# Two-layer conditioned transformer with three attention branches and a gated feed-forward

A Trainium2 kernel in raw Bass, and a series of changes to it. Each change is traced through the code, then its result is given.

Two layers run as one stream. Weight slabs come from HBM through a three-slot ring; the Scalar engine makes each slab's `w_hi`, the Vector engine its `w_lo`, and the Tensor engine multiplies in three passes. Beyond eight prologue tiles, the modulation columns `mod` come from tiles that the Pool queue loads into three `ada_raw` places in the order of `ADA_SEQ`; each `ada_next()` on the Vector engine waits for one tile and sums its products with `cond`. Norms, projections, sixteen heads of three kinds, a gated merge and a feed-forward follow in each layer. Semaphores with a count per layer order the engines, and `ada_used` counts the summed tiles, eight of them from the prologue.

## The inputs

The reference program's inputs, by name, type and shape:

~~~text
x: float32 [1, 256, 1024]
c: float32 [1, 1024]
w_ada: float32 [2, 1024, 6144]
b_ada: float32 [2, 6144]
norm1: float32 [2, 1024]
w_in: float32 [2, 1024, 6224]
g_cq: float32 [2, 768]
w_uq: float32 [2, 768, 768]
g_ckv: float32 [2, 256]
w_ukv: float32 [2, 256, 1024]
qn_mla: float32 [2, 96]
kn_mla: float32 [2, 96]
qn_moba: float32 [2, 64]
kn_moba: float32 [2, 64]
qn_dsa: float32 [2, 64]
kn_dsa: float32 [2, 64]
w_br_a: float32 [2, 512, 1024]
w_br_b: float32 [2, 256, 1024]
w_br_c: float32 [2, 256, 1024]
w_out: float32 [2, 1024, 1024]
norm2: float32 [2, 1024]
w_gu: float32 [2, 1024, 5632]
w_down: float32 [2, 2816, 1024]
~~~

## The kernel

This version passes the check below. Parts that the changes do not touch are left out, as marked.

~~~python
from contextlib import ExitStack
import numpy as np
import concourse.bass as bass
from concourse import mybir
F32 = mybir.dt.float32
F32R = mybir.dt.float32r
ALU = mybir.AluOpType
ACT = mybir.ActivationFunctionType
AX_X = mybir.AxisListType.X
P = 128
D = 1024
T = 256
DEPTH = 2
KT = D // P
TT = T // P
HD = 64
EPS = 1e-6
ROPE_THETA = 10000.0
A_HEADS, A_NOPE, A_ROPE, A_QK, A_V = 8, 64, 32, 96, 64
Q_RANK, KV_RANK = 768, 256
B_HEADS = C_HEADS = 4
IDX_HEADS, IDX_DIM = 16, 32
N_KEEP = min(256, T // 4)
D_FF = -(-8 * D // (3 * 256)) * 256
C_CKV = Q_RANK
C_KR = C_CKV + KV_RANK
C_B = C_KR + A_ROPE
C_C = C_B + 3 * B_HEADS * HD
C_IQ = C_C + 3 * C_HEADS * HD
C_IK = C_IQ + IDX_HEADS * IDX_DIM
C_IW = C_IK + IDX_DIM
C_G = C_IW + IDX_HEADS
C_BV = C_B + 2 * B_HEADS * HD
C_CV = C_C + 2 * C_HEADS * HD
RING = 3
SLAB = 2048
PA, PB = 2048, C_G - 2048
CB = PB // 3
FG = D_FF // 256
S_A = 0
S_B = S_A + KT
S_GATE0 = S_B + KT
S_UQ = S_GATE0 + 2
S_UKV = S_UQ + 3
S_GATE1 = S_UKV + 1
S_BR = S_GATE1 + 10
S_OUT = S_BR + 4
S_FF = S_OUT + 4
S_DOWN0 = S_FF + 4
S_PAIR = S_DOWN0 + 1
NS = S_PAIR + 3 * (FG - 2) + 1
NEG = -1.0e30
TAKEN = -3.0e38
IDX_SCALE = float((IDX_DIM * IDX_HEADS) ** -0.5)
SLOPES = [2.0 ** (-8.0 * (i + 1) / (B_HEADS + C_HEADS)) for i in range(B_HEADS + C_HEADS)]
R_N1, R_N2, R_GQ, R_GKV = 48, 56, 64, 70
ROWS = 72
SH1, SC1, G1, SH2, SC2, G2 = (KT * j for j in range(6))
ADA = [(SH1 + c, SC1 + c) for c in range(KT)] + [(G1 + c, G1 + c + 1) for c in range(0, KT, 2)] \
    + [(SH2 + c, SC2 + c) for c in range(KT)] + [(G2 + c, G2 + c + 1) for c in range(0, KT, 2)]
A_P, A_B, A_W, A_F = 0, 8, 12, 20
N_ADA = len(ADA)
ADA_SEQ = []
for _l in range(DEPTH):
    _tiles = [(_l, A_B + i) for i in range(12)]
    ADA_SEQ += [(*_tiles[i], i % 3) for i in range(6)] + [(*_tiles[i], i % 2) for i in range(6, 12)]
    _tiles = [(_l, A_F + i) for i in range(4)] + ([(_l + 1, A_P + i) for i in range(8)] if _l + 1 < DEPTH else [])
    ADA_SEQ += [(*t, i % 3) for i, t in enumerate(_tiles)]
K_ID = 0
K_CM = K_ID + P
K_ND = K_CM + P + T
K_COS = K_ND + P + T
K_SIN = K_COS + TT * A_ROPE
K_FAC = K_SIN + TT * A_ROPE
K_ALL = K_FAC + 2 * TT * 2 * B_HEADS
N_GAIN = 2 * A_QK + 4 * HD
def constants():
    t = np.zeros((P, K_ALL), np.float32)
    t[:, K_ID:K_ID + P] = np.eye(P)
    for tok in range(TT):
        q = tok * P + np.arange(P)[:, None]
# ... lines 82 to 91 left out
        for kind in range(2):
            for h in range(B_HEADS):
                t[:, K_FAC + kind * 16 + tok * 8 + h] = HD ** -0.5 / SLOPES[2 * h + kind]
                t[:, K_FAC + kind * 16 + tok * 8 + 4 + h] = 1.0
    return t
class Event:
    def __init__(self, sem, per_layer):
        self.sem, self.per_layer = sem, per_layer
    def at(self, l, n):
        return l * self.per_layer + n
class Chain:
    def __init__(self, eng, event):
        self.eng, self.event, self.n = eng, event, 0
    def __call__(self, ins):
        ins.then_inc(self.event.sem, 1)
        self.n += 1
        self.eng.wait_ge(self.event.sem, self.n)
def slab_words(s):
    if S_B <= s < S_GATE0:
        return PB
    return 2 * Q_RANK if S_UQ <= s < S_UKV else SLAB
def gate_slab_no(g):
    return S_GATE0 + g if g < 2 else S_GATE1 + g - 2
def gate_bank(g):
    return 7 - g if g < 2 else g % 3 if g < 6 else g % 2
def gu_slab(i, kg):
    return S_PAIR + 3 * (i - 2) + kg
def down_slab(i):
    return S_DOWN0 if i == 0 else S_PAIR + 3 * (i - 1) + 2 if i < FG - 1 else NS - 1
HEADS = [("b", h) for h in range(B_HEADS)] + [("a", h) for h in range(A_HEADS)] + [("c", h) for h in range(C_HEADS)]
NH = len(HEADS)
def head_slope(kind, h):
    return 1.0 if kind == "a" else SLOPES[2 * h + (kind == "c")]
BR_BANKS = ((4, 6, 2), (0, 2, 4))
PAIR_Y = [4, 5, 0, 1, 2, 3, 6, 7]
GATE_STEPS = [1, 3, 5, 8, 10, 12, 15, 18]
GATE_AT = {GATE_STEPS[2 * i + 1]: 8 + i for i in range(4)}
NORM_BANKS = ((6, 7), (2, 3))
def build(nc, x, c, ada, slabs, vec, gain_rows, const, out):
    with ExitStack() as ctx:
        def sb(name, shape, dt=F32):
            return ctx.enter_context(nc.sbuf_tensor(name, shape, dt))
        def event(name, per_layer):
            return Event(ctx.enter_context(nc.semaphore(name)), per_layer)
# ... lines 136 to 202 left out
        def merged(hf):
            return proj[:, hf, 0:1024]
        def gate(g):
            if g < 6:
                at = [C_IQ, 1024, C_C][g // 2]
                return proj[:, g % 2, at:at + 512]
            return own[:, (g - 6) * 512:(g - 5) * 512]
        bank = [ctx.enter_context(nc.psum_tensor(f"bank{i}", [P, 512], F32)) for i in range(8)]
# ... lines 211 to 302 left out
        def _(sp):
            def load(l, s):
                n = l * NS + s
                if n >= RING:
                    sp.wait_ge(lo_ready.sem, n - RING + 1)
                w = slab_words(s)
                sp.dma_start(raw[:, n % RING, 0:w], slabs[l, s, :, 0:w]).then_inc(raw_in[n % RING].sem, 16)
            def load_ada_pro(k):
                if k == 7:
                    sp.wait_ge(coef_done.sem, 1)
                sp.dma_start(ada_pro[k % 7], ada[0, A_P + k]).then_inc(apro_in[k].sem, 16)
            sp.dma_start(cond[0:1, :], c.unsqueeze(0)).then_inc(cond_in.sem, 16)
            for m in range(2):
                sp.dma_start(x_t[:, 4 * m:4 * m + 4, :].rearrange("p a t -> p (a t)"),
                             x[:, 4 * T * m:4 * T * (m + 1)]).then_inc(x_in[m].sem, 16)
            load_ada_pro(0)
            load(0, 0)
# ... lines 320 to 327 left out
            for l in range(DEPTH):
                for s in range(KT if l == 0 else 0, NS):
                    if s == S_B:
                        if l:
# ... lines 332 to 338 left out
            sp.wait_ge(out_stored.sem, 16 * KT // 2)
        @block.gpsimd
        def _(pool):
            nc.gpsimd.memset(eps, EPS).then_inc(zeros_ok.sem, 1)
            nc.gpsimd.memset(ones_row, 1.0).then_inc(ones_ok.sem, 1)
            nc.gpsimd.memset(ones[:], 1.0).then_inc(ones_ok.sem, 1)
            nc.gpsimd.memset(kz_t[:], 0.0).then_inc(zeros_ok.sem, 1)
            nc.gpsimd.memset(ikz[:], 0.0).then_inc(zeros_ok.sem, 1)
            def load_ada(n):
                l, tile, place = ADA_SEQ[n]
                before = [i for i in range(n) if ADA_SEQ[i][2] == place]
                pool.wait_ge(ada_used.sem, KT + (before[-1] + 1 if before else 0))
                pool.dma_start(ada_raw[place], ada[l, tile]).then_inc(ada_in[place].sem, 16)
            n = 0
            for l in range(DEPTH):
                for _ in range(10):
                    load_ada(n)
                    n += 1
                pool.wait_ge(scored.sem, scored.at(l, B_HEADS + A_HEADS))
                for _ in range(2):
                    load_ada(n)
                    n += 1
                pool.wait_ge(pv_done.sem, pv_done.at(l, NH))
                for _ in range(12 if l + 1 < DEPTH else 4):
                    load_ada(n)
                    n += 1
        @block.tensor
        def _(pe):
            pe.wait_ge(ones_ok.sem, 1)
            pe.wait_ge(cond_in.sem, 16)
            for m in range(2):
                last = nc.tensor.matmul(bank[m][:, :], ones_row, cond[0:1, 512 * m:512 * (m + 1)], start=True, stop=True)
            last.then_inc(cond_row.sem, 1)
            def busy(n):
                for _ in range(n):
                    nc.tensor.matmul(bank[2][:, 0:T], kz_t[:, 0, 0:P], kz_t[:, 0, :], start=True, stop=True)
            pe.wait_ge(zeros_ok.sem, 2)
            busy(5)
            pe.wait_ge(ones_ok.sem, 2)
            def slab(l, s):
                pe.wait_ge(lo_ready.sem, lo_ready.at(l, s + 1))
                return (l * NS + s) % RING
            def passes(b_out, st_hi, st_lo, mv_hi, mv_lo, start, stop):
                nc.tensor.matmul(b_out, st_hi, mv_hi, start=start, stop=False, skip_group_check=True)
                nc.tensor.matmul(b_out, st_hi, mv_lo, start=False, stop=False, skip_group_check=True)
                return nc.tensor.matmul(b_out, st_lo, mv_hi, start=False, stop=stop, skip_group_check=True)
            def channel_tile(slot, o, col, offs, act_hi, act_lo, opens, first, final):
                for n, off in enumerate(offs):
                    last = passes(o, w_hi[:, slot, off + col:off + col + P], w_lo[:, slot, off + col:off + col + P],
                                  act_hi[n], act_lo[n], first and opens and n == 0, final and n == len(offs) - 1)
                return last
            def channel_slab(slot, tiles, first, final):
                for o, col, offs, act_hi, act_lo, opens in tiles:
                    last = channel_tile(slot, o, col, offs, act_hi, act_lo, opens, first, final)
                return last
            def norm_sum(l, which, p):
                if l == 0 and which == 0 and p < 2:
                    pe.wait_ge(sqv_done.sem, p + 1)
                else:
                    pe.wait_ge(sq_done.sem, sq_done.at(l, 4 * which + p - 1))
                b = bank[NORM_BANKS[which][0]]
                for kk in range(2):
                    for t in range(TT):
                        at = kk * T + t * P
                        last = nc.tensor.matmul(b[:, t:t + 1], norm_sq[p][:, at:at + P], ones[:, 0:1],
                                                start=(p == 0 and kk == 0 and t == 0), stop=(p == 3 and kk == 1),
                                                skip_group_check=True)
                if p == 3:
                    last.then_inc(ss_done.sem, 1)
            def norm_spread(l, which):
                pe.wait_ge(rs_done.sem, rs_done.at(l, which + 1))
                for t in range(TT):
                    last = nc.tensor.transpose(bank[NORM_BANKS[which][1]][:, t * P:(t + 1) * P], rs_rep[:, t, :], ident)
                last.then_inc(rs_tp.sem, 1)
            def gate_slab(l, g, tiles=(0, 1)):
                s = gate_slab_no(g)
                slot = slab(l, s)
                if g >= 5:
                    pe.wait_ge(gate_out.sem, gate_out.at(l, g - 2 if g < 8 else g - 1))
                hi, lo = [h_hi[:, k, :] for k in range(KT)], [h_lo[:, k, :] for k in range(KT)]
                last = channel_slab(slot, [(bank[gate_bank(g)][:, m * T:(m + 1) * T], m * P,
# ... lines 420 to 436 left out
            for l in range(DEPTH):
# ... lines 438 to 557 left out
                def scores(n):
# ... lines 559 to 567 left out
                    nc.tensor.matmul(b[:, 0:P], q[:, 0:P], k[:, 0:P], start=True, stop=True)
                    nc.tensor.matmul(b[:, P:P + T], q[:, P:T], k[:, :], start=True, stop=True).then_inc(scored.sem, 1)
                def turn_p(n):
                    pe.wait_ge(p_ready.sem, p_ready.at(l, n + 1))
                    if n >= 2:
                        pe.wait_ge(pt_out.sem, pt_out.at(l, n - 1))
                    for j in range(3):
                        last = nc.tensor.transpose(bank[6 + n % 2][:, j * P:(j + 1) * P],
                                                   p_sb[n % 4][:, j * P:(j + 1) * P], ident)
                    last.then_inc(p_tp.sem, 1)
# ... lines 578 to 601 left out
                for hf in range(2):
                    banks = BR_BANKS[hf]
                    def branch(slot, b0, base, k0, n_k):
                        hi, lo = [y_hi[:, k0 + k, :] for k in range(n_k)], [y_lo[:, k0 + k, :] for k in range(n_k)]
                        return channel_slab(slot, [(bank[b0 + m // 2][:, (m % 2) * T:(m % 2 + 1) * T], m * P,
                                                    [base + 512 * k for k in range(n_k)], hi, lo, m % 2 == 0)
                                                   for m in range(4)], True, True)
                    s = S_BR + 2 * hf
                    pe.wait_ge(y_lo_done.sem, y_lo_done.at(l, (B_HEADS + A_HEADS) // 2))
                    if hf:
                        pe.wait_ge(gate_out.sem, gate_out.at(l, 12))
# ... lines 613 to 651 left out
                def gate_up_tiles(slot, k, i):
                    for e in range(2):
                        for m in range(2):
                            col = 1024 * (k % 2) + 512 * i + 256 * e + m * P
                            last = passes(bank[4 + 2 * i + e][:, m * T:(m + 1) * T], w_hi[:, slot, col:col + P],
                                          w_lo[:, slot, col:col + P], h_hi[:, k, :], h_lo[:, k, :],
                                          k == 0 and m == 0, k == KT - 1)
                    return last
# ... lines 660 to 700 left out
        def _(act):
# ... lines 702 to 704 left out
            def table(func):
                link(nc.scalar.activation(small[:, 7:8], eps, func))
            def hi(l, s):
                n, w = l * NS + s, slab_words(s)
                act.wait_ge(raw_in[n % RING].sem, 16 * (n // RING + 1))
                if n >= RING:
                    act.wait_ge(slab_used.sem, n - RING + 1)
                nc.scalar.activation(w_hi[:, n % RING, 0:w], raw[:, n % RING, 0:w], ACT.Copy).then_inc(hi_ready.sem, 1)
            def norm_squares(l, which):
                for p in range(4):
# ... lines 715 to 720 left out
                    else:
                        act.wait_ge(x_in[1].sem, 16)
                    nc.scalar.activation(norm_sq[p], x_t[:, 2 * p:2 * p + 2, :].rearrange("p a t -> p (a t)"),
                                         ACT.Square).then_inc(sq_done.sem, 1)
            def norm_std(l, which):
                act.wait_ge(ss_done.sem, ss_done.at(l, which + 1))
                nc.scalar.activation(std_t, bank[NORM_BANKS[which][0]][:, 0:TT], ACT.Sqrt, bias=eps, scale=1.0 / D)\
                    .then_inc(std_done.sem, 1)
            def norm_scaled(l, which, k):
                act.wait_ge(xr_done.sem, xr_done.at(l, 4 * which + k // 2 + 1))
                if k >= 4:
                    act.wait_ge(hlo_done.sem, hlo_done.at(l, KT * which + k - 3))
                at = (SH2 if which else SH1) + k
                nc.scalar.activation(norm_h[k % 4], norm_x[k % 4], ACT.Identity, bias=mod[:, l, at:at + 1],
                                     scale=coef[:, l, 8 * which + k:8 * which + k + 1]).then_inc(hs_done.sem, 1)
            def norm_hi(l, which, k):
                act.wait_ge(hs_done.sem, hs_done.at(l, KT * which + k + 1))
                nc.scalar.activation(h_hi[:, k, :], norm_h[k % 4], ACT.Copy).then_inc(hhi_done.sem, 1)
            def norm_tiles(l, which):
                norm_scaled(l, which, 0)
                for k in range(KT):
                    if k == 0:
                        norm_hi(l, which, 0)
                        norm_scaled(l, which, 1)
                        continue
                    if k + 1 < KT:
                        norm_scaled(l, which, k + 1)
                    norm_hi(l, which, k)
            def gate_act(l, g):
                s = gate_slab_no(g)
                act.wait_ge(slab_used.sem, slab_used.at(l, s + 1))
                nc.scalar.activation(gate(g), bank[gate_bank(g)][:, :], ACT.Tanh, scale=0.5).then_inc(gate_out.sem, 1)
            def pass_a_out(l, n):
                if n < 7:
                    act.wait_ge(pa_done.sem, pa_done.at(l, n + 1))
                else:
                    act.wait_ge(slab_used.sem, slab_used.at(l, S_A + KT))
                at = PB + 512 * (n % 4)
                nc.scalar.activation(proj[:, n // 4, at:at + 512], bank[n][:, :], ACT.Copy).then_inc(chunk_out.sem, 1)
            def pass_b_out(l, n):
                if n < 5:
                    act.wait_ge(pb_done.sem, pb_done.at(l, n + 1))
                else:
                    act.wait_ge(slab_used.sem, slab_used.at(l, S_B + KT))
                at = CB * (n % 3)
                nc.scalar.activation(proj[:, n // 3, at:at + CB], bank[n][:, 0:CB], ACT.Copy).then_inc(chunk_out.sem, 1)
            for l in range(DEPTH):
                if l == 0:
# ... lines 769 to 778 left out
                    for k in range(KT):
# ... lines 780 to 782 left out
                        if k + 1 < KT:
                            hi(0, S_A + k + 1)
                else:
                    norm_std(l, 0)
                    norm_tiles(l, 0)
# ... lines 788 to 794 left out
                hi(l, S_B + 3)
                hi(l, S_B + 4)
                act.wait_ge(iq_tp.sem, iq_tp.at(l, 1))
                for j in range(2):
                    nc.scalar.activation(iq_t[:, 2 * j:2 * j + 2, :].rearrange("p a t -> p (a t)"), bank[6 + j][:, :],
                                         ACT.Copy).then_inc(iqt_done.sem, 1)
                hi(l, S_B + 5)
                hi(l, S_B + 6)
                hi(l, S_B + 7)
                hi(l, S_GATE0)
                hi(l, S_GATE0 + 1)
                for n in range(6):
                    pass_b_out(l, n)
                hi(l, S_UQ)
                act.wait_ge(chunk_out.sem, chunk_out.at(l, 14))
                act.wait_ge(ada_used.sem, KT + (24 if l else 0) + 6)
                for m, (c0, n) in enumerate(((0, Q_RANK), (Q_RANK, KV_RANK))):
                    for t in range(TT):
                        if m:
                            act.wait_ge(cq_ss.sem, cq_ss.at(l, t + 1))
                        nc.scalar.activation(acc[:, 1536 + Q_RANK * (t % 2):1536 + Q_RANK * (t % 2) + n],
                                             proj[:, t, c0:c0 + n], ACT.Square,
                                             accum_out=ssc[:, 2 * m + t:2 * m + t + 1]).then_inc(cq_ss.sem, 1)
                act.wait_ge(cq_tp.sem, cq_tp.at(l, 1))
                for k in range(KT):
                    nc.scalar.activation(y_hi[:, k, :], bank[k // 2][:, (k % 2) * T:(k % 2 + 1) * T], ACT.Copy,
                                         scale=cols[:, l, R_GQ + k:R_GQ + k + 1]).then_inc(cq_hi.sem, 1)
                gate_act(l, 0)
                hi(l, S_UQ + 1)
                def pair_squares(kind, base):
                    nc.scalar.activation(acc[:, 0:1024].rearrange("p (t n) -> p t n", t=TT),
                                         proj[:, :, base:base + 512], ACT.Square).then_inc(psq_done.sem, 1)
# ... lines 827 to 869 left out
                act.wait_ge(mss_done.sem, mss_done.at(l, 1))
                nc.scalar.activation(acc[:, 0:1024].rearrange("p (t h d) -> p t h d", t=TT, h=A_HEADS), k_nope,
                                     ACT.Square).then_inc(msq_done.sem, 1)
                nc.scalar.activation(ss16, ss16, ACT.Sqrt, bias=eps, scale=1.0 / A_QK).then_inc(mstd_done.sem, 1)
# ... lines 874 to 933 left out
                def silu_glu(i):
                    par = i % 2
                    if i == 0:
                        act.wait_ge(gu_first.sem, gu_first.at(l, 1))
                    else:
                        act.wait_ge(slab_used.sem, slab_used.at(l, (S_FF + 3 if i == 1 else gu_slab(i, 1)) + 1))
                    nc.scalar.activation(silu_g[par], bank[4 + 2 * par][:, :], ACT.Silu).then_inc(silu_done.sem, 1)
                    act.wait_ge(glu_done.sem, glu_done.at(l, i + 1))
                    nc.scalar.activation(glu_hi[par], glu[par], ACT.Copy).then_inc(glu_hi_done.sem, 1)
# ... lines 943 to 962 left out
        def _(dve):
            link = Chain(dve, dve_chain)
            for p in range(2):
                if p == 0:
                    dve.wait_ge(x_in[0].sem, 16)
                xs = x_t[:, 2 * p:2 * p + 2, :].rearrange("p a t -> p (a t)")
                nc.vector.tensor_tensor(norm_sq[p], xs, xs, ALU.mult).then_inc(sqv_done.sem, 1)
# ... lines 970 to 972 left out
            def lo(l, s):
                n, w = l * NS + s, slab_words(s)
                dve.wait_ge(hi_ready.sem, n + 1)
                nc.vector.tensor_tensor(w_lo[:, n % RING, 0:w], raw[:, n % RING, 0:w], w_hi[:, n % RING, 0:w],
                                        ALU.subtract).then_inc(lo_ready.sem, 1)
            def ada_sum(place, l, tile):
                for e, col in enumerate(ADA[tile]):
                    w = place[:, D * e:D * (e + 1)]
                    ins = nc.vector.tensor_tensor_reduce(w, w, cond[:], 1.0, cols[:, l, col:col + 1], ALU.mult, ALU.add,
                                                         mod[:, l, col:col + 1])
                ins.then_inc(ada_used.sem, 1)
            state = {"ada": 0}
            def ada_next(count=1):
                for _ in range(count):
                    n = state["ada"]
                    l, tile, place = ADA_SEQ[n]
                    dve.wait_ge(ada_in[place].sem, 16 * sum(t[2] == place for t in ADA_SEQ[:n + 1]))
                    ada_sum(ada_raw[place], l, tile)
                    state["ada"] = n + 1
            def scale_coef(l, which, k0, n):
                dve.wait_ge(ada_used.sem, KT + state["ada"] if l or which else k0 + 1)
                at, row = (SC2, R_N2) if which else (SC1, R_N1)
                link(nc.vector.scalar_tensor_tensor(out=coef[:, l, 8 * which + k0:8 * which + k0 + n],
                                                    in0=mod[:, l, at + k0:at + k0 + n], scalar=1.0,
                                                    in1=cols[:, l, row + k0:row + k0 + n], op0=ALU.add, op1=ALU.mult))
            def norm_rs(l, which):
                dve.wait_ge(std_done.sem, std_done.at(l, which + 1))
                link(nc.vector.reciprocal(rs_t, std_t))
                nc.vector.tensor_copy(rs_rep, rs_t.unsqueeze(2).to_broadcast([P, TT, P])).then_inc(rs_done.sem, 1)
                dve.wait_ge(rs_tp.sem, rs_tp.at(l, which + 1))
                nc.vector.tensor_copy(rstd[:], bank[NORM_BANKS[which][1]][:, 0:T]).then_inc(rstd_done.sem, 1)
                dve.wait_ge(rstd_done.sem, rstd_done.at(l, which + 1))
            def norm_by_token(l, which, p):
                if p >= 2:
                    dve.wait_ge(hs_done.sem, hs_done.at(l, KT * which + 2 * p - 2))
                nc.vector.tensor_tensor(proj[:, 1, 2048 + 2 * T * (p % 2):2048 + 2 * T * (p % 2 + 1)]
                                        .rearrange("p (a t) -> p a t", a=2), x_t[:, 2 * p:2 * p + 2, :],
                                        rstd[:, :].unsqueeze(1).to_broadcast([P, 2, T]), ALU.mult)\
                    .then_inc(xr_done.sem, 1)
            def norm_lo(l, which, k):
                dve.wait_ge(hhi_done.sem, hhi_done.at(l, KT * which + k + 1))
                nc.vector.tensor_tensor(h_lo[:, k, :], norm_h[k % 4], h_hi[:, k, :], ALU.subtract)\
                    .then_inc(hlo_done.sem, 1)
            def norm_tiles(l, which):
                norm_by_token(l, which, 0)
                norm_by_token(l, which, 1)
                for k in range(KT):
                    norm_lo(l, which, k)
                    if k % 2 and k < 4:
                        norm_by_token(l, which, 2 + k // 2)
            dve.wait_ge(x_in[1].sem, 16)
            for l in range(DEPTH):
                if l == 0:
                    for k in range(KT):
                        dve.wait_ge(apro_in[k].sem, 16)
                        ada_sum(ada_pro[k % 7], 0, A_P + k)
                        scale_coef(0, 0, k, 1)
                        dve.sem_inc(coef_done.sem, 1)
                        if k == 0:
                            norm_rs(0, 0)
                            norm_by_token(0, 0, 0)
                            norm_by_token(0, 0, 1)
                        lo(0, S_A + k)
                        norm_lo(0, 0, k)
                        if k in (1, 3):
                            norm_by_token(0, 0, 2 + k // 2)
                else:
                    norm_rs(l, 0)
                    norm_tiles(l, 0)
                    for k in range(2, KT):
                        lo(l, S_A + k)
                lo(l, S_B)
                ada_next()
                lo(l, S_B + 1)
                ada_next()
                dve.wait_ge(chunk_out.sem, chunk_out.at(l, 8))
                for t in range(TT):
                    nc.vector.tensor_copy(ik_rep[:, t, :].rearrange("p (r d) -> p r d", r=4),
                                          proj[:, t, C_IK:C_IK + IDX_DIM].unsqueeze(1).to_broadcast([P, 4, IDX_DIM]))\
                        .then_inc(ikrep_done.sem, 1)
                lo(l, S_B + 2)
                ada_next()
                lo(l, S_B + 3)
                ada_next()
                lo(l, S_B + 4)
                lo(l, S_B + 5)
                ada_next()
                lo(l, S_B + 6)
                lo(l, S_B + 7)
                ada_next()
                dve.wait_ge(ik_tp.sem, ik_tp.at(l, 1))
                for r in range(4):
                    q = slice(32 * r, 32 * r + 32)
                    nc.vector.tensor_copy(ikz[q, r, :], bank[6][q, 0:T]).then_inc(ikz_done.sem, 1)
                lo(l, S_GATE0)
                ada_next()
                lo(l, S_GATE0 + 1)
                ada_next()
                lo(l, S_UQ)
                for k in range(KT):
                    dve.wait_ge(cq_hi.sem, cq_hi.at(l, 2 * (k // 2) + 2))
                    nc.vector.scalar_tensor_tensor(out=y_lo[:, k, :], in0=bank[k // 2][:, (k % 2) * T:(k % 2 + 1) * T],
                                                   scalar=cols[:, l, R_GQ + k:R_GQ + k + 1], in1=y_hi[:, k, :],
                                                   op0=ALU.mult, op1=ALU.subtract).then_inc(cq_lo.sem, 1)
                lo(l, S_UQ + 1)
                ada_next()
                def pair_sums(kind, ss):
                    dve.wait_ge(psq_done.sem, psq_done.at(l, kind + 1))
                    nc.vector.tensor_reduce(ss, acc[:, 0:1024].rearrange("p (m d) -> p m d", d=HD), AX_X, ALU.add)\
                        .then_inc(pss_done.sem, 1)
                pair_sums(0, ss16)
                dve.wait_ge(cq_std.sem, cq_std.at(l, 2))
                nc.vector.reciprocal(ssc, ssc).then_inc(cq_rstd.sem, 1)
                dve.wait_ge(gains_in.sem, gains_in.at(l, 16))
                dve.wait_ge(konst_in.sem, 16)
                kr = proj[:, :, C_KR:C_KR + A_ROPE]
                half = A_ROPE // 2
                cos = konst[:, K_COS:K_COS + TT * A_ROPE].rearrange("p (t d) -> p t d", t=TT)
                sin = konst[:, K_SIN:K_SIN + TT * A_ROPE].rearrange("p (t d) -> p t d", t=TT)
                link(nc.vector.tensor_tensor(krw, kr, kr, ALU.mult))
                link(nc.vector.tensor_reduce(krss, krw, AX_X, ALU.add))
                link(nc.vector.tensor_tensor(kr, kr, gains[:, A_QK + A_NOPE:2 * A_QK].unsqueeze(1)
                                             .to_broadcast([P, TT, A_ROPE]), ALU.mult))
                nc.vector.tensor_tensor(krr, kr, cos, ALU.mult)
                nc.vector.tensor_tensor(krw[:, :, 0:half], kr[:, :, half:], sin[:, :, 0:half], ALU.mult)
                link(nc.vector.tensor_tensor(krw[:, :, half:], kr[:, :, 0:half], sin[:, :, half:], ALU.mult))
                link(nc.vector.tensor_tensor(krr, krr, krw, ALU.add))
                dve.sem_inc(kr_done.sem, 1)
                lo(l, S_UQ + 2)
                ada_next()
                pair_sums(1, ss16b)
                def pair_norm(kind, base, ss, g0, fac):
                    dve.wait_ge(pstd_done.sem, pstd_done.at(l, kind + 1))
                    v = proj[:, :, base:base + 512].rearrange("p t (g d) -> p t g d", d=HD)
                    link(nc.vector.reciprocal(ss, ss))
                    link(nc.vector.tensor_tensor(ss, ss, konst[:, fac:fac + 16], ALU.mult))
                    for m in range(2):
                        gm = gains[:, g0 + HD * m:g0 + HD * (m + 1)].unsqueeze(1).unsqueeze(1)\
                            .to_broadcast([P, TT, 4, HD])
                        ins = nc.vector.tensor_tensor(v[:, :, 4 * m:4 * m + 4, :], v[:, :, 4 * m:4 * m + 4, :], gm,
                                                      ALU.mult)
                    link(ins)
                    nc.vector.tensor_tensor(v, v, ss.rearrange("p (t g) -> p t g", t=TT).unsqueeze(3)
                                            .to_broadcast([P, TT, 8, HD]), ALU.mult).then_inc(pn_done.sem, 1)
                pair_norm(0, C_C, ss16, 2 * A_QK + 2 * HD, K_FAC + 16)
                lo(l, S_UKV)
                for h in range(IDX_HEADS):
                    dve.wait_ge(relu_done.sem, relu_done.at(l, h + 1))
                    if h:
                        dve.wait_ge(idx_acc.sem, idx_acc.at(l, 2 * h))
                    for t, (c0, c1) in enumerate(((0, P), (P, P + T))):
                        wt = proj[:, t, C_IW + h:C_IW + h + 1]
                        if h == 0:
                            ins = nc.vector.tensor_scalar(score[:, c0:c1], relu_b[h % 4][:, c0:c1], wt, None, ALU.mult)
                        else:
                            ins = nc.vector.scalar_tensor_tensor(out=score[:, c0:c1], in0=relu_b[h % 4][:, c0:c1],
                                                                 scalar=wt, in1=score[:, c0:c1], op0=ALU.mult,
# ... lines 1130 to 1139 left out
                def top_keys(t, rounds):
                    v = score[:, 0:P] if t == 0 else score[:, P:P + T]
                    for _ in range(rounds):
                        link(nc.vector.max(top8, v))
                        link(nc.vector.match_replace(v, top8, v, TAKEN))
                def k_rows(kind):
                    dve.wait_ge(pair_tp.sem, pair_tp.at(l, kind + 1))
                    for e in range(2):
                        q = slice(HD * e, HD * (e + 1))
                        nc.vector.tensor_copy(kz_t[q, 4 * kind + e:4 * kind + 4:2, :],
                                              bank[5 + 2 * kind][q, :].rearrange("p (a t) -> p a t", a=2))\
                            .then_inc(kz_out.sem, 1)
# ... lines 1152 to 1157 left out
                qv = q_a.rearrange("p (m d) -> p m d", d=A_QK)
                q4 = q_a.rearrange("p (t h d) -> p t h d", t=TT, h=A_HEADS)
                link(nc.vector.tensor_tensor(qv, qv, gains[:, 0:A_QK].unsqueeze(1).to_broadcast([P, 16, A_QK]), ALU.mult))
                rot = q4[:, :, :, A_NOPE:A_QK]
                ra = acc[:, 1536:2048].rearrange("p (t h d) -> p t h d", t=TT, h=A_HEADS)
                rb = acc[:, 2048:2560].rearrange("p (t h d) -> p t h d", t=TT, h=A_HEADS)
                nc.vector.tensor_tensor(ra, rot, cos.unsqueeze(2).to_broadcast([P, TT, A_HEADS, A_ROPE]), ALU.mult)
                nc.vector.tensor_tensor(rb[:, :, :, 0:half], rot[:, :, :, half:], sin[:, :, 0:half].unsqueeze(2)
                                        .to_broadcast([P, TT, A_HEADS, half]), ALU.mult)
                link(nc.vector.tensor_tensor(rb[:, :, :, half:], rot[:, :, :, 0:half], sin[:, :, half:].unsqueeze(2)
                                             .to_broadcast([P, TT, A_HEADS, half]), ALU.mult))
                link(nc.vector.tensor_tensor(rot, ra, rb, ALU.add))
                dve.wait_ge(msq_done.sem, msq_done.at(l, 2))
                link(nc.vector.tensor_reduce(ss16b, acc[:, 0:1024].rearrange("p (m d) -> p m d", d=A_NOPE), AX_X,
                                             ALU.add))
                sb3 = ss16b.rearrange("p (t h) -> p t h", t=TT)
                nc.vector.tensor_tensor(sb3, sb3, krss.unsqueeze(2).to_broadcast([P, TT, A_HEADS]), ALU.add)\
                    .then_inc(mss_done.sem, 1)
                lo(l, S_GATE1 + 3)
# ... lines 1177 to 1179 left out
                nc.vector.tensor_tensor(qv, qv, ss16.unsqueeze(2).to_broadcast([P, 16, A_QK]), ALU.mult)\
                    .then_inc(mqk_done.sem, 1)
                kv = k_a.rearrange("p (t h d) -> p t h d", t=TT, h=A_HEADS)
                link(nc.vector.tensor_tensor(kv[:, :, :, 0:A_NOPE], k_nope, gains[:, A_QK:A_QK + A_NOPE].unsqueeze(1)
                                             .unsqueeze(1).to_broadcast([P, TT, A_HEADS, A_NOPE]), ALU.mult))
                dve.wait_ge(mstd_done.sem, mstd_done.at(l, 2))
                link(nc.vector.reciprocal(ss16b, ss16b))
                nc.vector.tensor_tensor(kv[:, :, :, 0:A_NOPE], kv[:, :, :, 0:A_NOPE],
                                        sb3.unsqueeze(3).to_broadcast([P, TT, A_HEADS, A_NOPE]), ALU.mult)
                nc.vector.tensor_tensor(kv[:, :, :, A_NOPE:], krr.unsqueeze(2).to_broadcast([P, TT, A_HEADS, A_ROPE]),
                                        sb3.unsqueeze(3).to_broadcast([P, TT, A_HEADS, A_ROPE]), ALU.mult)\
                    .then_inc(mqk_done.sem, 1)
                for g in range(4, 7):
                    lo(l, S_GATE1 + g)
                for kind in range(2):
                    dve.wait_ge(mla_tp.sem, mla_tp.at(l, kind + 1))
                    for b in range(2, 4):
                        m = A_HEADS * kind + 2 * b
                        nc.vector.tensor_copy(qk_t[0:A_QK, m:m + 2, :].rearrange("p a t -> p (a t)"),
                                              bank[4 + b][0:A_QK, :]).then_inc(mla_out_d.sem, 1)
                    if kind == 0:
                        lo(l, S_GATE1 + 7)
                def scores_max(n):
                    kind, h = HEADS[n]
                    mask = {"a": causal, "b": neg_dist, "c": sel_nd[:]}[kind]
                    slope = head_slope(kind, h)
                    dve.wait_ge(scored.sem, scored.at(l, n + 1))
                    if n >= 4:
                        dve.wait_ge(p_tp.sem, p_tp.at(l, n - 3))
                    for t, (c0, c1) in enumerate(((0, P), (P, P + T))):
                        nc.vector.tensor_tensor_reduce(p_sb[n % 4][:, c0:c1], bank[4 + n % 2][:, c0:c1], mask[:, c0:c1],
                                                       1.0, NEG, ALU.add, ALU.max, rowmax[n % 2][:, t:t + 1])\
# ... lines 1212 to 1215 left out
                def normalize(n):
                    dve.wait_ge(exped.sem, exped.at(l, 2 * n + 2))
                    link(nc.vector.reciprocal(rinv[n % 2], rowsum[n % 2]))
                    for t, (c0, c1) in enumerate(((0, P), (P, P + T))):
                        ins = nc.vector.tensor_scalar(p_sb[n % 4][:, c0:c1], p_sb[n % 4][:, c0:c1],
                                                      rinv[n % 2][:, t:t + 1], None, ALU.mult)
                    ins.then_inc(p_ready.sem, 1)
                for n in range(NH + 5):
                    if n < NH:
                        scores_max(n)
                    if 1 <= n <= NH:
                        normalize(n - 1)
                    if 5 <= n < NH + 4 and n % 2:
                        pair = (n - 5) // 2
                        dve.wait_ge(y_hi_done.sem, y_hi_done.at(l, pair + 1))
                        nc.vector.tensor_tensor(y_lo[:, PAIR_Y[pair], :], bank[2 + pair % 2][:, 0:T],
                                                y_hi[:, PAIR_Y[pair], :], ALU.subtract).then_inc(y_lo_done.sem, 1)
                    if n - 2 in GATE_AT:
                        lo(l, gate_slab_no(GATE_AT[n - 2]) + 2)
                    for step in range(2 * n, 2 * n + 2) if n < 5 else range(n + 5, n + 6):
                        if step < 16:
                            top_keys(step // 8, 1)
                    if n == 11:
                        link(nc.vector.tensor_scalar(score[:], score[:], TAKEN / 2, NEG, ALU.is_ge, ALU.mult))
                        link(nc.vector.tensor_tensor(sel_nd[:], score[:], neg_dist, ALU.add))
                    if n in (15, 17):
                        ada_next()
                for hf in range(2):
                    banks = BR_BANKS[hf]
                    for m in range(2):
                        lo(l, S_BR + 2 + 2 * hf + m)
                    dve.wait_ge(slab_used.sem, slab_used.at(l, S_BR + 2 * hf + 1))
                    for q in range(2):
                        nc.vector.scalar_tensor_tensor(out=merged(hf)[:, 512 * q:512 * (q + 1)], in0=gate(2 * hf + q),
                                                       scalar=1.0, in1=bank[banks[0] + q][:, :], op0=ALU.add,
                                                       op1=ALU.mult).then_inc(m_first.sem, 1)
                    dve.wait_ge(m_first.sem, m_first.at(l, 2 * hf + 2))
                    dve.wait_ge(slab_used.sem, slab_used.at(l, S_BR + 2 * hf + 2))
                    for q in range(2):
                        g = 2 * hf + q
                        m_ = merged(hf)[:, 512 * q:512 * (q + 1)]
# ... lines 1257 to 1296 left out
                def ada_step(i):
                    if l == 0:
                        ada_next(2 if i == 5 else 1)
                    elif 2 <= i < 6:
                        ada_next()
                lo(l, S_FF + 2)
                lo(l, S_FF + 3)
# ... lines 1304 to 1332 left out
def k_rows_of(w, k0, k):
    return w[k0 * P:(k0 + k) * P].reshape(k, P, -1).transpose(1, 0, 2)
def lay_slabs(w_in, w_uq, w_ukv, w_br_a, w_br_b, w_br_c, w_out, w_gu, w_down):
    t = np.zeros((NS, P, SLAB), np.float32)
    def put(s, a):
        a = a.reshape(P, -1)
        t[s, :, :a.shape[1]] = a
# ... lines 1340 to 1353 left out
    def gu(k0, k, i):
        a = k_rows_of(w_gu, k0, k).reshape(P, k, 2, D_FF)
        return a[:, :, :, 256 * i:256 * (i + 1)]
# ... lines 1357 to 1364 left out
def lay_vectors(b_ada, norm1, norm2, g_cq, g_ckv):
    rows = np.concatenate([a.reshape(DEPTH, -1, P) for a in (b_ada, norm1, norm2, g_cq, g_ckv)], 1)
    return np.ascontiguousarray(rows.transpose(2, 0, 1)).reshape(P, DEPTH * ROWS)
def lay_ada(w_ada):
    t = np.empty((DEPTH, N_ADA, P, 2, D), np.float32)
    for n, cols in enumerate(ADA):
        for e, col in enumerate(cols):
            t[:, n, :, e, :] = w_ada[:, :, col * P:(col + 1) * P].transpose(0, 2, 1)
    return t.reshape(DEPTH, N_ADA, P, 2 * D)
_SLABS = ["w_in", "w_uq", "w_ukv", "w_br_a", "w_br_b", "w_br_c", "w_out", "w_gu", "w_down"]
_GAINS = ["qn_mla", "kn_mla", "qn_moba", "kn_moba", "qn_dsa", "kn_dsa"]
def kernel(**inputs):
# ... lines 1377 to 1389 left out
    args = [nc.dram_tensor(n, v.shape, mybir.dt.from_np(v.dtype), kind="ExternalInput").ap() for n, v in arrays.items()]
    out = nc.dram_tensor("out_0_dram", (P, KT * T), F32, kind="ExternalOutput").ap()
# ... lines 1392 to 1396 left out
~~~

## The check

Each version is built for the chip and then run in the instruction-level simulator with its race detector on. The run must end, and the outputs must be finite and agree with the reference within bounds. A version can fail by a data race (a PSUM bank conflict among them), a semaphore race, a deadlock, NaN or inf, wrong values, a read of memory that it has not written, or a refusal by the build. The simulator fills memory that was never written with NaN and refuses most reads of bytes that still belong to an earlier tile.

## Change 1, to the kernel above

~~~diff
--- before.py
+++ after.py
@@ -1020,7 +1020,6 @@
                     norm_lo(l, which, k)
                     if k % 2 and k < 4:
                         norm_by_token(l, which, 2 + k // 2)
-            dve.wait_ge(x_in[1].sem, 16)
             for l in range(DEPTH):
                 if l == 0:
                     for k in range(KT):
~~~

The change removes the Vector engine's only printed wait on `x_in[1]`, which stood just before the layer loop. Two things are to be checked: whether `std_done`, awaited in `norm_rs`, orders `norm_by_token`'s reads of the second half of `x_t` behind that load, and whether no Vector instruction ahead of `norm_rs` touches that half.

`norm_by_token` reads `x_t[:, 2 * p:2 * p + 2, :]`, so p = 2 and 3 need blocks 4 to 7, which the load with m = 1 writes and `x_in[1]` counts. All these calls follow `norm_rs(0, 0)`, which opens on `std_done` at 1. `norm_std` raises it behind `ss_done` at 1, and the Tensor engine raises that on the last matmul of `norm_sum` with p = 3, behind `sq_done` at 2. The Squares counted there stand behind Scalar's own `act.wait_ge(x_in[1].sem, 16)`. The Trainium skill, page "DMA: Bandwidth & Descriptors", states that the full 16 means all data has landed. Every link is a semaphore wait, so `std_done` carries the load's completion to the Vector engine.

Ahead of `norm_rs`, the two `tensor_tensor` products with p = 0 and 1 read blocks 0 to 3, behind `x_in[0]`. For k = 0, `ada_sum` works on `ada_pro`, `cond`, `cols` and `mod`, and `scale_coef` on `mod`, `cols` and `coef`. These touch the first half of `x_t` or none of it, so the removed wait ordered nothing that `std_done` does not.

Verdict: it passes the check.

Result: the version passed the check.

## Change 2, to the kernel above

~~~diff
--- before.py
+++ after.py
@@ -63,7 +63,7 @@
 ADA_SEQ = []
 for _l in range(DEPTH):
     _tiles = [(_l, A_B + i) for i in range(12)]
-    ADA_SEQ += [(*_tiles[i], i % 3) for i in range(6)] + [(*_tiles[i], i % 2) for i in range(6, 12)]
+    ADA_SEQ += [(*t, i % 2 if _l == 0 and i >= 6 else i % 3) for i, t in enumerate(_tiles)]
     _tiles = [(_l, A_F + i) for i in range(4)] + ([(_l + 1, A_P + i) for i in range(8)] if _l + 1 < DEPTH else [])
     ADA_SEQ += [(*t, i % 3) for i, t in enumerate(_tiles)]
 K_ID = 0
~~~

The change spreads the second layer's tiles 6 to 11 over three `ada_raw` places instead of two and leaves every load, wait and `ada_next` where it was. Two things are to be checked: whether `load_ada`'s waits for tiles 8 and 11 keep `ada_raw[2]` apart from other users of its bytes, and whether the `ada_used` count before the Squares into `acc` covers every earlier use of that place.

Tile 8 of layer 1 is `ADA_SEQ` entry 32 and now has place 2. Entry 29, tile 5, held that place before, so `load_ada` waits for `ada_used` at `KT + 30`. Tile 11 waits for entry 32, `KT + 33`, and for `scored`. The `ada_used` counts name earlier tiles only, and tile 8 is among the ten loads that Pool issues with no other wait.

Before the Squares into `acc`, Scalar waits at `act.wait_ge(ada_used.sem, KT + (24 if l else 0) + 6)`, which in layer 1 is `KT + 30` as well. This wait parts `acc` from the place inside it, and six tiles are enough while tiles 6 to 11 stay in places 0 and 1.

Now the sum of tile 5 releases two writers at once: the DMA of tile 8 and the Square into `acc[:, 1536 + Q_RANK * (t % 2):`. The wait on `ada_in[2]` for tile 8 belongs to the ninth call, after `lo(l, S_UQ + 1)`, and that call stands behind `cq_hi`, raised after the Squares. The two writes of `acc` are unordered, a data race.

Verdict: it fails with a data race.

Result: the version failed with a data race.

~~~text
RaceCondition: Single-core race (core 0)
WRITE(acc) without proper synchronization with prior op WRITE(acc) that updates ada_in2 to 144, but this WRITE only waited on ada_in2 >= 128. The prior op is SDMA packets on SWDGE queue 0 (qPoolDynamic) engines 0,1,2,3,4,5,6,7,8,9,10,11,12,13,14,15 (#32 on engine 0).
Prior Instruction I-440 :  PL DMACopy wait:S[ada_used]>=38 out=[dt.float32@acc_set:[[3072, 128], [1, 2048]]] in=[dt.float32@in_ada_dram_set+10485760:[[2048, 128], [1, 2048]]] queue=qPoolDynamic mode=Copy oob_is_err=True cce_op=AluOpType.bypass single_packet=False ant_dge_precooked=False  update:S[ada_in2]+=16
[cut]
~~~

## Change 3, to the kernel above

~~~diff
--- before.py
+++ after.py
@@ -63,7 +63,7 @@
 ADA_SEQ = []
 for _l in range(DEPTH):
     _tiles = [(_l, A_B + i) for i in range(12)]
-    ADA_SEQ += [(*_tiles[i], i % 3) for i in range(6)] + [(*_tiles[i], i % 2) for i in range(6, 12)]
+    ADA_SEQ += [(*t, i % 2 if _l == 0 and i >= 6 else i % 3) for i, t in enumerate(_tiles)]
     _tiles = [(_l, A_F + i) for i in range(4)] + ([(_l + 1, A_P + i) for i in range(8)] if _l + 1 < DEPTH else [])
     ADA_SEQ += [(*t, i % 3) for i, t in enumerate(_tiles)]
 K_ID = 0
@@ -351,13 +351,14 @@
                 pool.dma_start(ada_raw[place], ada[l, tile]).then_inc(ada_in[place].sem, 16)
             n = 0
             for l in range(DEPTH):
-                for _ in range(10):
+                for _ in range(12 if l else 10):
                     load_ada(n)
                     n += 1
-                pool.wait_ge(scored.sem, scored.at(l, B_HEADS + A_HEADS))
-                for _ in range(2):
-                    load_ada(n)
-                    n += 1
+                if l == 0:
+                    pool.wait_ge(scored.sem, scored.at(l, B_HEADS + A_HEADS))
+                    for _ in range(2):
+                        load_ada(n)
+                        n += 1
                 pool.wait_ge(pv_done.sem, pv_done.at(l, NH))
                 for _ in range(12 if l + 1 < DEPTH else 4):
                     load_ada(n)
@@ -807,7 +808,7 @@
                     pass_b_out(l, n)
                 hi(l, S_UQ)
                 act.wait_ge(chunk_out.sem, chunk_out.at(l, 14))
-                act.wait_ge(ada_used.sem, KT + (24 if l else 0) + 6)
+                act.wait_ge(ada_used.sem, KT + (24 + 12 if l else 6))
                 for m, (c0, n) in enumerate(((0, Q_RANK), (Q_RANK, KV_RANK))):
                     for t in range(TT):
                         if m:
@@ -1041,6 +1042,8 @@
                     norm_tiles(l, 0)
                     for k in range(2, KT):
                         lo(l, S_A + k)
+                        ada_next()
+                    ada_next()
                 lo(l, S_B)
                 ada_next()
                 lo(l, S_B + 1)
@@ -1059,15 +1062,18 @@
                 ada_next()
                 lo(l, S_B + 6)
                 lo(l, S_B + 7)
-                ada_next()
+                if l == 0:
+                    ada_next()
                 dve.wait_ge(ik_tp.sem, ik_tp.at(l, 1))
                 for r in range(4):
                     q = slice(32 * r, 32 * r + 32)
                     nc.vector.tensor_copy(ikz[q, r, :], bank[6][q, 0:T]).then_inc(ikz_done.sem, 1)
                 lo(l, S_GATE0)
-                ada_next()
+                if l == 0:
+                    ada_next()
                 lo(l, S_GATE0 + 1)
-                ada_next()
+                if l == 0:
+                    ada_next()
                 lo(l, S_UQ)
                 for k in range(KT):
                     dve.wait_ge(cq_hi.sem, cq_hi.at(l, 2 * (k // 2) + 2))
@@ -1075,7 +1081,8 @@
                                                    scalar=cols[:, l, R_GQ + k:R_GQ + k + 1], in1=y_hi[:, k, :],
                                                    op0=ALU.mult, op1=ALU.subtract).then_inc(cq_lo.sem, 1)
                 lo(l, S_UQ + 1)
-                ada_next()
+                if l == 0:
+                    ada_next()
                 def pair_sums(kind, ss):
                     dve.wait_ge(psq_done.sem, psq_done.at(l, kind + 1))
                     nc.vector.tensor_reduce(ss, acc[:, 0:1024].rearrange("p (m d) -> p m d", d=HD), AX_X, ALU.add)\
@@ -1099,7 +1106,8 @@
                 link(nc.vector.tensor_tensor(krr, krr, krw, ALU.add))
                 dve.sem_inc(kr_done.sem, 1)
                 lo(l, S_UQ + 2)
-                ada_next()
+                if l == 0:
+                    ada_next()
                 pair_sums(1, ss16b)
                 def pair_norm(kind, base, ss, g0, fac):
                     dve.wait_ge(pstd_done.sem, pstd_done.at(l, kind + 1))
@@ -1238,7 +1246,7 @@
                     if n == 11:
                         link(nc.vector.tensor_scalar(score[:], score[:], TAKEN / 2, NEG, ALU.is_ge, ALU.mult))
                         link(nc.vector.tensor_tensor(sel_nd[:], score[:], neg_dist, ALU.add))
-                    if n in (15, 17):
+                    if l == 0 and n in (15, 17):
                         ada_next()
                 for hf in range(2):
                     banks = BR_BANKS[hf]
~~~

The change moves all twelve of the second layer's first `ada_next` calls ahead of `lo(l, S_B + 6)`, over three places, drops Pool's `scored` wait there and raises the `ada_used` threshold on the Scalar engine. Two things are to be checked: whether the bytes of each `ada_raw` place are free when its earlier load lands, and whether the raised count is reached without a circular wait.

In layer 1 tile m goes to place m % 3, and from tile 3 on its load waits for the sum of tile m - 3. Tiles 0 to 2 wait for `KT + 22` to `KT + 24`, behind Pool's `pv_done` wait of layer 0. Six calls stand in the loop over `k`, one follows it, and five follow `S_B`, `S_B + 1`, `S_B + 2`, `S_B + 3` and `S_B + 5`. Place 2 is thus done before `lo(l, S_B + 6)`; the kernel held tile 5 there until after `lo(l, S_B + 7)`, and places 0 and 1 past `S_UQ + 2`. No place is held longer, and what Scalar issues behind the raised wait follows all twelve sums.

That wait asks for 8 + 36 = 44, and 8 + 24 + 12 increments arrive. The last needs `lo(l, S_B + 5)`, whose `hi` Scalar issues earlier, and `chunk_out.at(l, 8)`, covered by Scalar's preceding wait for 14. Besides layer 0's `pv_done`, each load needs only a sum that is earlier in Vector's program. Pool skips the `scored` wait in layer 1, so nothing behind the Squares feeds the twelve sums, and no circle forms.

Verdict: it passes the check.

Result: the version passed the check.

## Change 4, on top of change 3

~~~diff
--- before.py
+++ after.py
@@ -808,7 +808,7 @@
                     pass_b_out(l, n)
                 hi(l, S_UQ)
                 act.wait_ge(chunk_out.sem, chunk_out.at(l, 14))
-                act.wait_ge(ada_used.sem, KT + (24 + 12 if l else 6))
+                act.wait_ge(ada_used.sem, KT + (24 if l else 0) + 6)
                 for m, (c0, n) in enumerate(((0, Q_RANK), (Q_RANK, KV_RANK))):
                     for t in range(TT):
                         if m:
~~~

The change lowers the second layer's `ada_used` threshold before the Squares into `acc` from twelve of that layer's tiles to six. Two things are to be checked: whether the `slab_used` wait in `hi(l, S_UQ)` puts those Squares behind the last `ada_sum` on `ada_raw[2]`, and whether Pool's `pv_done` wait holds the next load into that place until `acc` is free.

For `hi(l, S_UQ)` the `slab_used` wait is n - 2, so slab n - 3 has been used. `S_UQ` is `S_GATE0 + 2` and `S_GATE0` is `S_B + 8`, so that slab is `S_B + 7`. The Tensor engine takes a slab behind `lo_ready.at(l, s + 1)`, hence behind `lo(l, S_B + 7)`; the sync queue's load of `S_UQ` asks for the same `lo_ready` count. The twelfth `ada_next`, tile 11 and the last on place 2, stands after `lo(l, S_B + 5)`, two slabs earlier. The Trainium skill, page "PSUM — Partial Sum Buffer", calls the VectorE queue strict FIFO. The Squares therefore follow that sum whatever the smaller count asks.

The next load into place 2 is `ADA_SEQ` entry 38, among layer 1's last four, which Pool issues behind `pv_done.at(l, NH)`, sixteen heads. `pair_sums`, the reduce into `ss16b` and the add of `ra` and `rb` read `acc` before the head loop in Vector's program. `normalize` raises `p_ready` inside that loop, and `turn_p` of the last head needs it. Entry 38 finds those readers finished.

Verdict: it passes the check.

Result: the version passed the check.

## Change 5, on top of change 3

~~~diff
--- before.py
+++ after.py
@@ -63,7 +63,7 @@
 ADA_SEQ = []
 for _l in range(DEPTH):
     _tiles = [(_l, A_B + i) for i in range(12)]
-    ADA_SEQ += [(*t, i % 2 if _l == 0 and i >= 6 else i % 3) for i, t in enumerate(_tiles)]
+    ADA_SEQ += [(*_tiles[i], i % 3) for i in range(6)] + [(*_tiles[i], i % 2) for i in range(6, 12)]
     _tiles = [(_l, A_F + i) for i in range(4)] + ([(_l + 1, A_P + i) for i in range(8)] if _l + 1 < DEPTH else [])
     ADA_SEQ += [(*t, i % 3) for i, t in enumerate(_tiles)]
 K_ID = 0
~~~

The change returns the second layer's tiles 6 to 11 to two alternating `ada_raw` places, keeping the early loads and early `ada_next` calls. Two things are to be checked: whether `load_ada`'s `ada_used` wait and the `ada_in` count in `ada_next` agree on every reuse of a place, and whether the bytes of `ada_raw[0]` and `ada_raw[1]` have no other user while those tiles load and are summed.

Layer 1 now puts tiles 0, 3, 6, 8 and 10 in place 0, tiles 1, 4, 7, 9 and 11 in place 1, and tiles 2 and 5 in place 2. Tiles 6 and 7 wait for `ada_used` at `KT + 28` and `KT + 29`, the sums of tiles 3 and 4; tiles 8 to 11 wait for `KT + 31` to `KT + 34`, each the sum of tile m - 2. Layer 0 puts nine loads into each of places 0 and 1, so `ada_next` asks 12, 13 and 14 times 16 for the last three of these tiles in either place. Each reload follows the previous sum, each sum its own load, and sum m - 2 is earlier in Vector's program.

Tiles 10 and 11 are summed after `lo(l, S_B + 3)` and `lo(l, S_B + 5)`. The `scored` wait kept for layer 0 marks the other user of both places, the A-head operands `qk_t`. Vector's copies into `qk_t` stand far behind `lo(l, S_B + 5)`, and what Scalar writes behind its wait for 8 + 36 = 44 follows all twelve sums. Both places are free of tiles by then, and sooner than in the kernel, which held tiles there past `S_UQ + 2`.

Verdict: it passes the check.

Result: the version passed the check.
